# A change to a kernel

A Trainium2 kernel in raw Bass. Each change is traced through the code before it is run; then its result is given, and at the end why.

## The inputs

From the reference program:

~~~python
D_MODEL = 1024
BATCH = 1
SEQ = 512
DEPTH = 2
N_A_LAYERS = DEPTH // 2
N_B_LAYERS = DEPTH - N_A_LAYERS
D_FF = 2816
RWKV_HEAD = 64
RWKV_HEADS = D_MODEL // RWKV_HEAD
LORA_DECAY = 64
LORA_AAA = 64
LORA_GATE = 160
RWKV_LN_EPS = 64e-5
N_SHIFT_MIX = 6
DIFF_HEAD = 64
DIFF_HEADS = D_MODEL // (2 * DIFF_HEAD)
DIFF_V_HEAD = 2 * DIFF_HEAD
Q_BLOCK = 128
NORM_EPS = 1e-6
SUBLN_EPS = 1e-5
DEPTH_2 = 1
GRID_W = 64
CTX_LEN = 256
MLA_HEADS = 8
MLA_NOPE = 64
MLA_ROPE = 32
MLA_V = 64
Q_LORA = 256
KV_LORA = 128
MLA_WIDTH = MLA_HEADS * MLA_V
NA_HEADS = 8
NA_DIM = 64
NA_KR = 8
NA_KC = 16
NA_WIDTH = NA_HEADS * NA_DIM
ROPE_THETA = 10000.0
EPS = 1e-6
KV_SPLITS = (KV_LORA, MLA_ROPE, NA_WIDTH, NA_WIDTH)
Q_SPLITS = (Q_LORA, MLA_WIDTH, NA_WIDTH, NA_WIDTH, D_MODEL, D_MODEL)
KV_COLS = KV_LORA + MLA_ROPE + 2 * NA_WIDTH
IN_WIDTH = KV_COLS + Q_LORA + MLA_WIDTH + 2 * NA_WIDTH + 2 * D_MODEL
_drawn_inputs = setup_inputs
def setup_inputs(seed=0):
    out = dict(first_inputs(seed))
    for name, value in second_inputs(seed + 1).items():
        if name != "x":
            out[name + "_2"] = value
    return out
def setup_inputs(seed=0):
    import zlib
    import numpy as np
    out = dict(_drawn_inputs(seed))
    spreads = {}
    factors = {'ffn_norm': 3.217,
     'mix_norm': 4.511,
     'rwkv_w1': 8.0,
     'rwkv_w2': 8.0,
     'rwkv_a0': 4.823,
     'rwkv_k_k': 64.0,
     'rwkv_k_a': 8.0,
     'rwkv_ln_g': 53.89,
     'rwkv_ln_b': 50.595,
     'kv_norm': 6.767,
     'k_norm': 8.0,
     'diff_q_norm': 8.0,
     'diff_subln': 64.0,
     'ctx_2': 7.004,
     'c_ctx_2': 2.956,
     'b_mod_2': 8.0,
     'norm_g_2': 8.0,
     'g_cq_2': 8.0,
     'w_uq_2': 6.849,
     'g_ckv_2': 8.0,
     'rpb_2': 64.0}
    for name, (base, spread) in spreads.items():
        noise = np.random.default_rng([zlib.crc32(name.encode()), seed]).standard_normal(out[name].shape)
        drawn = base * np.exp(spread * noise) if base else spread * noise
        out[name] = __import__('jax').numpy.asarray(drawn.astype(out[name].dtype))
    for name, factor in factors.items():
        out[name] = (out[name] * factor).astype(out[name].dtype)
    return out
~~~

## The kernel

This version passes the check below. Parts that the changes do not touch are left out, as marked.

~~~python
import math
from contextlib import ExitStack
import numpy as np
import concourse.bass as bass
from concourse import mybir
F32 = mybir.dt.float32
F32R = mybir.dt.float32r
ALU = mybir.AluOpType
ACT = mybir.ActivationFunctionType
AX_X = mybir.AxisListType.X
P = 128
C = 1024
# ... lines 13 to 32 left out
MISC_BANK, TURNING = 7, 7
# ... lines 34 to 78 left out
def program(nc, I, K, out):
    with ExitStack() as ctx:
# ... lines 81 to 165 left out
        def take_bank():
            b = next_bank[0]
            next_bank[0] = (b + 1) % TURNING
# ... lines 169 to 246 left out
        def block_done(made, ids):
            for uid in ids[:-1]:
                dense_done.expect(("unit", uid))
            for j in made[:-1]:
                dense_done.expect(("job", j))
            dense_done.expect(("job", made[-1]), ("unit", ids[-1]))
        def add_jobs_of(name, part, bi):
            made = add_jobs((name, "up", part), bi, "dve", 4)
            block_done(made, layer[name, "up", part][bi])
        add_jobs("in", 0, "dve", 4)
        add_jobs("in", 1, "dve", 4)
        feed_plan("in")
        operand_plan("ffn00")
        rms_plan("ffn00")
        ffn_signals("ffn00", True)
        feed_plan("ffn00")
        rms_plan("mix")
        MIXES = ("w1", "a1", "g1", "r", "k", "v")
        mixed_made = signal("mixed_made", [(n, k) for n in MIXES for k in range(KC)])
        lora_done = signal("lora_done", [(n, k) for n in MIXES[:3] for k in range(KC)])
        add_jobs("lora", 0, "act", 4)
        for s, n in enumerate(MIXES[3:]):
            operand_plan(n)
            add_dense(("rkv", s), "act")
        close("rkv")
        LORA2 = ("w2", "a2", "g2")
        def wkv_steps(half):
            return ((["lora"] if half == 0 else []) + ["decay", "norm", "keys", "terms", "pairs"]
                    + [(s, lv) for lv in range(5) for s in "xd"] + ["refine", "full", "w", "gh", "z"]
                    + [("s", c) for c in ((1, 2, 3) if half == 0 else (0, 1, 2))] + ["out", "var", "y"])
        def wkv_uses(half):
            use = [("lw", "act", "za"), ("la", "act", "a"), ("lg", "act", "g")] if half == 0 else []
            use += [("kk", "dve", "n2"), ("mq0", "dve", "mq0"), ("mq1", "dve", "mq1"), ("bx0", "dve", "sd0"),
                    ("bx1", "dve", "sd1")]
            for lv in range(5):
                use.append((f"x{lv}", "dve", f"xm{lv}"))
                use += ([("nq0", "dve", "nq0"), ("nq1", "dve", "nq1")] if lv == 0 else
                        [(f"tr{lv}", "act", f"tr{lv}")])
                use += [(f"t{lv}", "act", f"it{lv}"), (f"i{lv}", "act", f"ii{lv}")]
            use += [("rx", "dve", "rx"), ("nv", "dve", "nv"), ("full", "act", "full"), ("w", "act", "w"),
                    ("bon", "dve", "bonus"), ("gh0", "dve", "gh0"), ("gh1", "dve", "gh1"), ("z", "dve", "z")]
            use += [(f"s{c}", "dve", f"s{c}") for c in ((1, 2, 3) if half == 0 else (0, 1, 2))]
            return use + [("out", "dve", "yc"), ("yt", "act", "yl")]
        def step_of(use):
            if use in ("lw", "la", "lg"):
                return "lora"
            if use in ("mq0", "mq1", "bx0", "bx1"):
                return "pairs"
            if use in ("nq0", "nq1"):
                return "x", 0
            if use[0] == "x" or use[:2] == "tr":
                return "x", int(use[-1])
            if use[0] == "s":
                return "s", int(use[1])
            if use[0] in "ti" and use[1:].isdigit():
                return "d", int(use[1])
            return {"kk": "decay", "rx": "refine", "nv": "refine", "full": "full", "w": "w", "bon": "gh", "gh0": "gh",
                    "gh1": "gh", "z": "z", "out": "out", "yt": "y"}[use]
        def wkv_done(half):
            act = (["za", "a", "g"] if half == 0 else []) + ["sq", "ep", "en", "ea", "root", "mh"]
            dve = (["lw"] if half == 0 else []) + ["cs", "cl", "n2", "rn", "am", "k2", "kk", "ma", "ka", "mb",
                                                    "mk", "mr", "mq0", "mq1", "sd0", "sd1", "ml"]
            for lv in range(5):
                act += ([f"tr{lv}"] if lv else []) + [f"ii{lv}", f"it{lv}"]
                dve += [f"xm{lv}"] + (["nq0", "nq1"] if lv == 0 else [])
            act += ["full", "w", "var", "std", "yl"]
            dve += ["rx", "nv", "bonus0", "bonus", "gh0", "gh1", "z"]
            dve += ["s0", "s1", "s2", "s3"] if half == 0 else ["s0", "s1", "s2"]
            dve += ["sum", "mean", "yc", "vsum", "rstd", "yn", "y1", "y"]
            pool = ["b2", "k3", "mi", "inv", "invt", "g", "clear"] + (["sb0"] if half else [])
            return [u[0] for u in wkv_uses(half) if u[0] != "bx0"], act, dve, pool
        WKV_ITEMS = [(m, half) for m in range(KC) for half in range(2)]
        lane_of = {item: i % WKV_LANES for i, item in enumerate(WKV_ITEMS)}
        WKV_ORDER, turns = [], []
        for lane in range(WKV_LANES):
            mine = [(lane, *item, step) for item in WKV_ITEMS if lane_of[item] == lane for step in wkv_steps(item[1])]
            turns.append([None] * (lane * WKV_SKEW) + mine)
        for i in range(max(len(t) for t in turns)):
            WKV_ORDER += [t[i] for t in turns if i < len(t) and t[i]]
        wkv_bank, wkv_before, held, turn = {}, {}, {}, 0
# ... lines 327 to 333 stand in the diff
        for lane in range(WKV_LANES):
            for item in WKV_ITEMS:
                if lane_of[item] == lane:
                    for s, names in zip((lane_pe, lane_act, lane_dve, lane_pool), wkv_done(item[1])):
                        for name in names:
                            s[lane].expect((*item, name))
        def done_in(signals, m, half, event):
            return signals[lane_of[m, half]].at((m, half, event))
        def lane_before(m, half):
            i = WKV_ITEMS.index((m, half)) - WKV_LANES
            return done_in(lane_dve, *WKV_ITEMS[i], "y") if i >= 0 else None
        close("wkv")
        operand_plan("y")
        add_dense("rwkv_o", "dve")
        feed_plan("rwkv_o")
        operand_plan("ffn01")
        rms_plan("ffn01")
        ffn_signals("ffn01", True)
        feed_plan("ffn01")
        operand_plan("kv")
        rms_plan("kv")
        add_dense("keys", "dve")
        add_dense("values", "dve", n=TB)
        operand_plan("ffn10")
        ffn_signals("ffn10", False)
        feed_plan("ffn10")
        operand_plan("q")
        rms_plan("q")
        add_dense("q", "dve")
        close("q")
        DIFF_STEPS = 5 * TB + 3
        DIFF_ORDER = woven(DIFF_HEADS, DIFF_STEPS, LANES, True)
        diff_last = {}
        for h, lane, s in DIFF_ORDER:
            tb, s = divmod(s, 5) if s < 5 * TB else (TB, s - 5 * TB)
            if s == 0 and tb < TB:
                lane_pe[lane].expect(("s", h, tb, 0))
                lane_pe[lane].expect(("s", h, tb, 1))
                lane_dve[lane].expect(("bias", h, tb, 0))
                lane_dve[lane].expect(("bias", h, tb, 1))
            elif s == 1 and tb < TB:
                for c in range(2):
                    lane_dve[lane].expect(("max", h, tb, c))
                    lane_act[lane].expect(("exp", h, tb, c))
            elif s == 2 and tb < TB:
                lane_dve[lane].expect(("p", h, tb))
            elif s == 3 and tb < TB:
                lane_pe[lane].expect(("turn", h, tb))
                lane_act[lane].expect(("turned", h, tb))
            elif s == 4 and tb < TB:
                lane_pe[lane].expect(("o", h, tb))
                lane_act[lane].expect(("o", h, tb))
            elif s == 0:
                lane_act[lane].expect(("sq", h))
                lane_act[lane].expect(("root", h))
                lane_dve[lane].expect(("rstd", h))
            elif s == 1:
                lane_dve[lane].expect(("normed", h))
                lane_pe[lane].expect(("out", h))
            diff_last[h] = lane
        for h in range(DIFF_HEADS):
            op_hi.expect(("diff_o", h))
            op_lo.expect(("diff_o", h))
        diff_prev = {h: next((g for g in range(h - 1, -1, -1) if diff_last[g] == diff_last[h]), None)
                     for h in range(DIFF_HEADS)}
        close("diff")
        add_dense("diff_o", "dve")
        feed_plan("diff_o")
        operand_plan("ffn11")
        rms_plan("ffn11")
        ffn_signals("ffn11", True)
        feed_plan("ffn11")
        rms_plan("mod")
        close("ffn11")
        mod_done = signal("mod_rows_pe", [(bi, ui) for bi in range(6) for ui in range(4)])
        mod_rows = signal("mod_rows_kept", range(6))
        feed_plan("ctx")
        rms_plan("ctx")
        operand_plan("h")
        operand_plan("hc")
# ... lines 414 to 428 left out
        def attention_plan(name):
            for hd, lane, s in ATTN_ORDER:
# ... lines 431 to 438 left out
                elif s == 2:
                    lane_dve[lane].expect((name, "rs", hd, tb))
                    lane_pe[lane].expect((name, "turn", hd, tb))
# ... lines 442 to 485 left out
        ps = ctx.enter_context(nc.psum_tensor("banks", [P, 8, T], F32))
# ... lines 487 to 612 left out
        two_ident = op[1][:, 2, 0:P]
# ... lines 614 to 658 left out
        def pe_program(pe):
# ... lines 660 to 694 left out
                                    mm = nc.tensor.matmul(o, l, r, start=first and t == 0 and job["opens"],
                                                          stop=last and t == 2, **skip)
                            if uid == ids[-1]:
                                mm.then_inc(*dense_done.by(("job", j)))
                            elif j == made[-1]:
                                mm.then_inc(*dense_done.by(("unit", uid)))
                        if hook:
                            hook(bi, ui)
            def rms_pass(name, fed, free, tiles=KC, w=T):
                pe.wait_ge(*summed.at((fed, tiles - 1)))
                pe.wait_ge(*free)
                nc.tensor.matmul(ps[:, MISC_BANK, 0:w], ones[:, :], sq_sum[:, 0:w], start=True,
                                 stop=True).then_inc(*rms_sum.by(name))
            def ffn(name, fed=None, free=None):
                def first_sums(bi, ui):
                    if fed and bi == 0 and ui == 2:
                        rms_pass(name, fed, free)
                for part, (f0, f1) in enumerate(FFN_PARTS):
                    dense_pass((name, "up", part), op, lambda k: op_lo.at((name, k)),
                               spans=[(i * P, P) for i in range(4)], hook=None if part else first_sums)
                    dense_pass((name, "down", part), hidden[name][:2], lambda k: hidden_lo.at((name, f0 + k)))
            def head_sums(kind, i, free):
                pe.wait_ge(*head_sq.at((kind, i)))
                pe.wait_ge(*free)
                nc.tensor.matmul(ps[:, MISC_BANK], headsum[:, :], sq[:, i % 2], start=True,
                                 stop=True).then_inc(*head_sum.by((kind, i)))
            pe.wait_ge(*consts_in.last())
            pe.wait_ge(*constants_made.at(0))
            pe.wait_ge(*packs_in.last())
            for i in range(2):
                mm = nc.tensor.transpose(ps[:, MISC_BANK, i * P:(i + 1) * P], packs[:, i], ident[:, :])
            mm.then_inc(*packs_turned.by(0))
            for k in range(KC):
                job = block_jobs["in", k // 4][k % 4]
                for before in jobs[job]["before"]:
                    pe.wait_ge(*emptied_at(before))
                pe.wait_ge(*x_in[k // 4].at(0))
                for tb in range(TB):
                    mm = nc.tensor.transpose(ps[:, jobs[job]["bank"], tb * P:(tb + 1) * P],
                                             x_rows[:, tb, k * P:(k + 1) * P], ident[:, :])
                mm.then_inc(*x_turned.by(k))
            ffn("ffn00", "in", vectors_ready.at(0))
            rms_pass("mix", "ffn00", rms_root.at("ffn00"))
            for n, outs in (("w1", ((0, 0, 64, 0),)), ("a1", ((1, 0, 64, 64),)), ("g1", ((2, 0, 128, 0), (3, 128, 160, 0)))):
                for uid in layer[n][0]:
                    u = units[uid]
                    pe.wait_ge(*arrived[u["ring"]].at(uid))
                    for kk in range(u["nk"]):
                        k = u["k0"] + kk
                        pe.wait_ge(*mixed_made.at((n, k)))
                        for i, c0, c1, p0 in outs:
                            job = jobs[block_jobs["lora", 0][i]]
                            if k == 0:
                                for before in job["before"]:
                                    pe.wait_ge(*emptied_at(before))
                            mm = nc.tensor.matmul(ps[p0:p0 + c1 - c0, job["bank"]], ring_raw[:, u["ring"], kk, c0:c1],
                                                  mixed[:, k % 4], start=k == 0, stop=k == KC - 1)
                        mm.then_inc(*lora_done.by((n, k)))
            for s, n in enumerate(MIXES[3:]):
                dense_pass(("rkv", s), op, lambda k: op_lo.at((n, k)))
            fence("rkv")
            pe.wait_ge(*wkv_ready.at(0))
            pe.wait_ge(*masks_in.last())
            pe.wait_ge(*x_spilled.at(0))
            for lane, m, half, step in WKV_ORDER:
                L = Lane(lane, m, half)
                by_pe, by_act, by_dve, by_pool = lane_pe[lane], lane_act[lane], lane_dve[lane], lane_pool[lane]
                def bank(use):
                    prior = wkv_before[m, half, use]
                    if prior:
                        emptier, key = prior
                        pe.wait_ge(*emptier.at(key))
                    return wkv_bank[m, half, use]
                def at(event):
                    return m, half, event
                def pairs(lhs, use):
                    for e in range(2):
                        b, h0 = bank(f"{use}{e}"), e * HEAD
                        for tb in range(2):
                            mm = nc.tensor.matmul(ps[:, b, tb * 256:(tb + 1) * 256],
# ... lines 775 to 780 stand in the diff
                        for j, (uid, rhs) in enumerate(zip(ids, rows)):
                            u = units[uid]
                            p0, n = u["base"], u["part"]
                            pe.wait_ge(*arrived[u["ring"]].at(uid))
                            mm = nc.tensor.matmul(ps[:, b], ring_raw[p0:p0 + n, u["ring"], 0, 0:P], rhs[p0:p0 + n, :],
                                                  start=j == 0, stop=j == len(ids) - 1)
                        mm.then_inc(*by_pe.by(at(use)))
                elif step == "decay":
                    b = bank("kk")
                    pe.wait_ge(*by_act.at(at("sq")))
                    nc.tensor.matmul(ps[:, b, 0:HT], headsum[:, :], L.t[7], start=True,
                                     stop=True).then_inc(*by_pe.by(at("kk")))
                elif step == "pairs":
                    pe.wait_ge(*by_dve.at(at("mr")))
                    pairs(L.bt, "mq")
                    for e in range(2):
                        b, h0 = bank(f"bx{e}"), e * HEAD
                        for tb in range(2):
                            mm = nc.tensor.matmul(ps[:, b, tb * P:(tb + 1) * P], L.ar[h0:h0 + HEAD, tb, 0, :],
                                                  L.bt[h0:h0 + HEAD, tb * P:(tb + 1) * P], start=True, stop=True)
                    mm.then_inc(*by_pe.by(at("bx1")))
                elif step[0] == "x":
                    lv = step[1]
                    b = bank(f"x{lv}")
                    if lv == 0:
                        pe.wait_ge(*by_act.at(at("mh")))
                        pe.wait_ge(*by_pool.at(at("inv")))
                    else:
                        pe.wait_ge(*by_act.at(at(f"ii{lv - 1}")))
                    for p in range(4):
                        mm = nc.tensor.matmul(ps[:, b, p * P:(p + 1) * P], L.mh[:, p], L.inv[:, p], start=True, stop=True)
                    mm.then_inc(*by_pe.by(at(f"x{lv}")))
                    if lv == 0:
                        pairs(L.kt, "nq")
                    else:
                        src = (L.ar[:, :, 0, :], blocks(L.t[0]), blocks(L.t[1]), blocks(L.v))[lv - 1]
                        b = bank(f"tr{lv}")
                        if lv == 2:
                            pe.wait_ge(*by_pool.at(at("b2")))
                        if lv == 3:
                            pe.wait_ge(*by_pool.at(at("k3")))
                        for tb in range(2):
                            mm = nc.tensor.transpose(ps[:, b, tb * P:(tb + 1) * P], src[:, tb], ident[:, :])
                        mm.then_inc(*by_pe.by(at(f"tr{lv}")))
                elif step[0] == "d":
                    lv = step[1]
                    b = bank(f"t{lv}")
                    if lv == 0:
                        pe.wait_ge(*by_pool.at(at("invt")))
                    else:
                        pe.wait_ge(*by_act.at(at(f"it{lv - 1}")))
                    pe.wait_ge(*by_dve.at(at(f"xm{lv}")))
                    for p in range(4):
                        mm = nc.tensor.matmul(ps[:, b, p * P:(p + 1) * P], L.xm[:, p], L.inv_t[:, p], start=True, stop=True)
                    mm.then_inc(*by_pe.by(at(f"t{lv}")))
                    b = bank(f"i{lv}")
                    for p in range(4):
                        mm = nc.tensor.matmul(ps[:, b, p * P:(p + 1) * P], L.inv_t[:, p], L.xm[:, p], start=True, stop=True)
                    mm.then_inc(*by_pe.by(at(f"i{lv}")))
                elif step == "refine":
                    b = bank("rx")
                    pe.wait_ge(*by_act.at(at("ii4")))
                    pe.wait_ge(*by_dve.at(at("ml")))
                    for p in range(4):
                        for part in (L.mh, L.ml):
                            mm = nc.tensor.matmul(ps[:, b, p * P:(p + 1) * P], part[:, p], L.inv[:, p],
                                                  start=part is L.mh, stop=part is L.ml)
                    mm.then_inc(*by_pe.by(at("rx")))
                    b = bank("nv")
                    pe.wait_ge(*by_dve.at(at("nq1")))
                    pe.wait_ge(*by_act.at(at("tr4")))
                    for p in range(4):
                        e, tb = p // 2, p % 2
                        mm = nc.tensor.matmul(ps[:, b, p * HEAD:(p + 1) * HEAD], L.nq[:, p, 0, :],
                                              L.vn[:, tb, e * HEAD:(e + 1) * HEAD], start=True, stop=True)
                    mm.then_inc(*by_pe.by(at("nv")))
                elif step == "full":
                    b = bank("full")
                    pe.wait_ge(*by_act.at(at("it4")))
                    pe.wait_ge(*by_dve.at(at("rx")))
                    for p in range(4):
                        mm = nc.tensor.matmul(ps[:, b, p * P:(p + 1) * P], L.xm[:, p], L.inv_t[:, p], start=True, stop=True)
                    mm.then_inc(*by_pe.by(at("full")))
                elif step == "w":
                    b = bank("w")
                    pe.wait_ge(*by_act.at(at("full")))
                    pe.wait_ge(*by_dve.at(at("nv")))
                    for p in range(4):
                        mm = nc.tensor.matmul(ps[:, b, p * P:(p + 1) * P], L.full[:, p], L.av[:, p], start=True, stop=True)
                    mm.then_inc(*by_pe.by(at("w")))
                elif step == "gh":
                    b = bank("bon")
                    pe.wait_ge(*by_dve.at(at("bonus0")))
                    nc.tensor.matmul(ps[:, b, 0:HT], headsum[:, :], L.t[6], start=True,
                                     stop=True).then_inc(*by_pe.by(at("bon")))
                    for j in range(2):
                        b, j0 = bank(f"gh{j}"), j * HEAD
                        if j == 0:
                            pe.wait_ge(*by_act.at(at("w")))
                        for tb in range(2):
                            for e in range(2):
                                h0, p = e * HEAD, 2 * e + tb
                                nc.tensor.matmul(ps[h0:h0 + HEAD, b, tb * HEAD:(tb + 1) * HEAD],
                                                 L.w[j0:j0 + HEAD, p, 0:HEAD], L.bn[j0:j0 + HEAD, tb, h0:h0 + HEAD],
                                                 start=True, stop=True)
                        for tb in range(2):
                            for e in range(2):
                                h0, p = e * HEAD, 2 * e + tb
                                o = ps[h0:h0 + HEAD, b, P + tb * HEAD:P + (tb + 1) * HEAD]
                                nc.tensor.matmul(o, L.bn[j0:j0 + HEAD, tb, h0:h0 + HEAD], L.w[j0:j0 + HEAD, p, HEAD:P],
                                                 start=True, stop=False)
                                mm = nc.tensor.matmul(o, L.kn[j0:j0 + HEAD, tb, h0:h0 + HEAD],
                                                      L.vn[j0:j0 + HEAD, tb, h0:h0 + HEAD], start=False, stop=True)
                        mm.then_inc(*by_pe.by(at(f"gh{j}")))
                elif step == "z":
                    b = bank("z")
                    for p in range(4):
                        e, tb = p // 2, p % 2
                        mm = nc.tensor.matmul(ps[e * HEAD:(e + 1) * HEAD, b, tb * P:(tb + 1) * P], L.w[:, p, 0:HEAD],
                                              L.mq[:, p, 1, :], start=True, stop=True)
                    mm.then_inc(*by_pe.by(at("z")))
                elif step[0] == "s":
                    c = step[1]
                    b = bank(f"s{c}")
                    if c == 0:
                        pe.wait_ge(*by_pool.at(at("sb0")))
                        pe.wait_ge(*by_dve.at(at("gh1")))
                    else:
                        pe.wait_ge(*by_dve.at(at(f"s{c - 1}")))
                    nc.tensor.matmul(ps[:, b, 0:P], L.gbd[:, c], L.sbd[:, c], start=True,
                                     stop=True).then_inc(*by_pe.by(at(f"s{c}")))
                elif step == "out":
                    b, opened = bank("out"), False
                    for tb in range(2):
                        for e in range(2):
                            p = 2 * e + tb
                            o = ps[:, b, tb * P + e * HEAD:tb * P + (e + 1) * HEAD]
                            nc.tensor.matmul(o, L.mq[:, p, 1, :], L.w[:, p, HEAD:P], start=not opened, stop=False,
                                             skip_group_check=True)
                            opened = True
                            nc.tensor.matmul(o, L.nq[:, p, 1, :], L.vn[:, tb, e * HEAD:(e + 1) * HEAD], start=False,
                                             stop=False, skip_group_check=True)
                    pe.wait_ge(*by_dve.at(at("s3" if half == 0 else "s2")))
                    for c in range(4):
                        if c or half:
                            j0 = (c % 2) * CHUNK
                            mm = nc.tensor.matmul(ps[j0:j0 + CHUNK, b, (c // 2) * P:(c // 2 + 1) * P],
                                                  L.t[3][:, c * CHUNK:(c + 1) * CHUNK], L.sbd[:, c], start=False,
                                                  stop=c == 3, skip_group_check=True)
                    mm.then_inc(*by_pe.by(at("out")))
                elif step == "y":
                    b = bank("yt")
                    pe.wait_ge(*by_dve.at(at("yn")))
                    for tb in range(2):
                        mm = nc.tensor.transpose(ps[:, b, tb * P:(tb + 1) * P], L.t[1][:, tb * P:(tb + 1) * P], ident[:, :])
                    mm.then_inc(*by_pe.by(at("yt")))
            fence("wkv")
            dense_pass("rwkv_o", op, lambda k: op_lo.at(("y", k)))
            ffn("ffn01", "rwkv_o", rms_root.at("mix"))
            def first_keys(bi, ui):
                if bi == 0 and ui == 2:
                    rms_pass("kv", "ffn01", rms_root.at("ffn01"))
                    pe.wait_ge(*rms_ready.at("kv"))
                    for tb in range(TB):
                        mm = nc.tensor.matmul(ps[:, MISC_BANK, tb:tb + 1], rstd[0:1, tb * P:(tb + 1) * P], ones[0:1, 0:1],
                                              start=True, stop=True)
                    mm.then_inc(*rcol_turned.by(0))
                elif bi == 1:
                    head_sums("k", ui, head_root.at(("k", ui - 1)) if ui else rcol_ready.at(0))
            def later_keys(bi, ui):
                if bi == 0:
                    head_sums("k", 4 + ui, head_root.at(("k", 3 + ui)))
            dense_pass("keys", op, lambda k: op_lo.at(("kv", k)), hook=first_keys)
            dense_pass("values", op, lambda k: op_lo.at(("kv", k)), natural=True, hook=later_keys)
            ffn("ffn10")
            def first_queries(bi, ui):
                if bi == 0 and ui == 2:
                    rms_pass("q", "ffn10", head_root.at(("k", 7)))
                elif bi == 0 and ui == 3:
                    pe.wait_ge(*lam_in.at(0))
                    pe.wait_ge(*rms_root.at("q"))
                    nc.tensor.matmul(ps[:, MISC_BANK, 0:256], ones[0:1, :], lam[0:1, 0:256], start=True,
                                     stop=True).then_inc(*lam_sum.by(0))
                elif bi == 1:
                    head_sums("q", ui, head_root.at(("q", ui - 1)) if ui else lam_dots.at("read"))
            dense_pass("q", op, lambda k: op_lo.at(("q", k)), hook=first_queries)
            for i in range(4, KC):
                head_sums("q", i, head_root.at(("q", i - 1)))
            fence("q")
            pe.wait_ge(*head_done.at(("q", KC - 1)))
            for h, lane, s in DIFF_ORDER:
                A, B, g = 2 * lane, 2 * lane + 1, diff_prev[h]
                tb, s = divmod(s, 5) if s < 5 * TB else (TB, s - 5 * TB)
                n = (tb + 1) * P
                if tb < TB and s == 0:
                    for c, b in ((0, A), (1, B)):
                        if tb:
                            pe.wait_ge(*lane_act[lane].at(("o" if c else "turned", h, tb - 1)))
                        elif g is not None and c == 0:
                            pe.wait_ge(*op_lo.at(("diff_o", g)))
                        r0 = c * HEAD
                        nc.tensor.matmul(ps[:, b, 0:n], q[r0:r0 + HEAD, h, tb * P:(tb + 1) * P], kT[r0:r0 + HEAD, h, 0:n],
                                         start=True, stop=True).then_inc(*lane_pe[lane].by(("s", h, tb, c)))
                elif tb < TB and s == 3:
                    pe.wait_ge(*lane_dve[lane].at(("p", h, tb)))
                    for kt in range(tb + 1):
                        mm = nc.tensor.transpose(ps[:, A, kt * P:(kt + 1) * P], S[:, lane, 0, kt * P:(kt + 1) * P], ident[:, :])
                    mm.then_inc(*lane_pe[lane].by(("turn", h, tb)))
                elif tb < TB and s == 4:
                    pe.wait_ge(*lane_act[lane].at(("turned", h, tb)))
                    for kt in range(tb + 1):
                        mm = nc.tensor.matmul(ps[:, B, 0:P], aT[:, lane, kt * P:(kt + 1) * P], V[:, kt, h * P:(h + 1) * P],
                                              start=kt == 0, stop=kt == tb)
                    mm.then_inc(*lane_pe[lane].by(("o", h, tb)))
                elif tb == TB and s == 1:
                    pe.wait_ge(*lane_dve[lane].at(("normed", h)))
                    for i in range(TB):
                        mm = nc.tensor.transpose(ps[:, A, i * P:(i + 1) * P], O[:, lane, i], ident[:, :])
                    mm.then_inc(*lane_pe[lane].by(("out", h)))
            fence("diff")
            pe.wait_ge(*op_lo.at(("diff_o", DIFF_HEADS - 1)))
            dense_pass("diff_o", op, lambda k: op_lo.at(("diff_o", k)))
            ffn("ffn11", "diff_o", head_root.at(("q", KC - 1)))
            fence("ffn11")
            rms_pass("mod", "ffn11", rms_root.at("ffn11"))
            pe.wait_ge(*sc_ready.at(0))
            for bi, ids in enumerate(layer["mod"]):
                if bi == 2:
                    pe.wait_ge(*ctx_in.at(0))
                    for k in range(KC):
                        if k >= 4:
                            pe.wait_ge(*ctx_kept.at(k - 4))
                        for tb in range(CTX // P):
                            mm = nc.tensor.transpose(ps[:, 2 + k % 4, tb * P:(tb + 1) * P], c_in[:, tb, k * P:(k + 1) * P],
                                                     ident[:, :])
                        mm.then_inc(*ctx_turned.by(k))
                elif bi == 3:
                    rms_pass("ctx", "ctx", rms_root.at("mod"), w=CTX)
                if bi >= 2:
# ... lines 1020 to 1038 left out
            nc.tensor.matmul(ps[0:QK, MISC_BANK], swap[NOPE:QK, :], ka[NOPE:QK, 0, 0:T], start=True,
# ... lines 1040 to 1048 left out
            def swaps(bi, ui):
                for i in range(4):
# ... lines 1051 to 1053 left out
                    nc.tensor.matmul(ps[0:QK, MISC_BANK], swap[:, :], qa[:, hd], start=True,
                                     stop=True).then_inc(*q_swapped.by(hd))
            dense_pass("uq", cq, lambda k: op_lo.at(("cq", k)), spans=[(i * QK, QK) for i in range(4)], hook=swaps)
            def attention(name, scores, value, prev_ready):
                probs_, turned_ = probs[name]
                for hd, lane, s in ATTN_ORDER:
# ... lines 1060 to 1071 left out
                    elif s == 2:
# ... lines 1073 to 1076 left out
                        mm.then_inc(*lane_pe[lane].by((name, "turn", hd, tb)))
# ... lines 1078 to 1121 left out
        def act_program(act):
# ... lines 1123 to 1156 left out
            def root(name, dst, free=None, channels=C, w=T):
# ... lines 1158 to 1160 left out
                nc.scalar.activation(dst, ps[:, MISC_BANK, 0:w], ACT.Sqrt, bias=eps[:, EPS_NORM:EPS_NORM + 1],
# ... lines 1162 to 1200 left out
            def head_sqrt(kind, i, free):
# ... lines 1202 to 1204 left out
                nc.scalar.activation(kv_tmp[:, :], ps[:, MISC_BANK], ACT.Sqrt, bias=eps[:, EPS_NORM:EPS_NORM + 1],
# ... lines 1206 to 1242 left out
            for lane, m, half, step in WKV_ORDER:
# ... lines 1244 to 1246 left out
                def bank(use):
                    return wkv_bank[m, half, use]
# ... lines 1249 to 1375 left out
            for h, lane, s in DIFF_ORDER:
# ... lines 1377 to 1385 left out
                elif tb < TB and s == 3:
                    act.wait_ge(*lane_pe[lane].at(("turn", h, tb)))
# ... lines 1388 to 1473 left out
            def attention(name, scale):
                probs_, turned_ = probs[name]
                for hd, lane, s in ATTN_ORDER:
# ... lines 1477 to 1483 left out
                    elif s == 3 and tb % 2:
                        act.wait_ge(*lane_pe[lane].at((name, "turn", hd, tb)))
# ... lines 1486 to 1546 left out
        def dve_program(dve):
# ... lines 1548 to 1643 left out
            nc.vector.tensor_copy(vecs[:, :], ps[:, MISC_BANK, 0:2 * P]).then_inc(*vectors_ready.by(0))
# ... lines 1645 to 1697 left out
            nc.vector.tensor_scalar(two_ident, ident[:, :], 2.0, None, ALU.mult).then_inc(*wkv_ready.by(0))
# ... lines 1699 to 1702 left out
            for lane, m, half, step in WKV_ORDER:
# ... lines 1704 to 1707 left out
                def bank(use):
                    return wkv_bank[m, half, use]
                def at(event):
                    return m, half, event
                def masked_pairs(use, dst, e):
                    dve.wait_ge(*by_pe.at(at(f"{use}{e}")))
                    nc.vector.tensor_tensor(dst[:, 2 * e:2 * e + 2],
                                            ps[:, bank(f"{use}{e}")].rearrange("p (q a t) -> p q a t", q=2, a=2),
                                            masks[:, :, :].unsqueeze(1).broadcast_to([P, 2, 2, P]),
# ... lines 1717 to 1754 left out
                elif step == "pairs":
                    masked_pairs("mq", L.mq, 0)
                    masked_pairs("mq", L.mq, 1)
                    for e in range(2):
                        dve.wait_ge(*by_pe.at(at("bx1")))
                        nc.vector.tensor_tensor(L.inv[:, 2 * e:2 * e + 2], blocks(ps[:, bank(f"bx{e}"), 0:HT]),
                                                seed[:, 0].unsqueeze(1).broadcast_to([P, 2, P]),
# ... lines 1762 to 1764 left out
                elif step[0] == "x":
# ... lines 1766 to 1769 left out
                    nc.vector.tensor_tensor(L.xm, blocks(ps[:, bank(f"x{lv}")]),
                                            level[:, lv].unsqueeze(1).broadcast_to([P, 4, P]),
# ... lines 1772 to 1775 left out
                elif step == "refine":
                    dve.wait_ge(*by_pe.at(at("rx")))
                    nc.vector.scalar_tensor_tensor(out=L.xm, in0=blocks(ps[:, bank("rx")]), scalar=-1.0,
                                                   in1=f32(two_ident).unsqueeze(1).broadcast_to([P, 4, P]), op0=ALU.mult,
# ... lines 1780 to 1815 left out
                elif step == "out":
# ... lines 1817 to 1824 left out
                    nc.vector.tensor_tensor(heads_(L.t[1]), heads_(ps[:, b, 0:HT]),
                                            sm[:, 4:8].unsqueeze(2).broadcast_to([P, 4, HEAD]),
                                            ALU.add).then_inc(*by_dve.by(at("yc")))
                elif step == "var":
# ... lines 1829 to 1833 left out
                    nc.vector.tensor_tensor(heads_(L.t[1]), heads_(L.t[1]),
                                            sm[:, 8:12].unsqueeze(2).broadcast_to([P, 4, HEAD]),
# ... lines 1836 to 1870 left out
            for bi, ids in enumerate(layer["keys"]):
                for ui, uid in enumerate(ids):
                    convert(uid)
                    if bi == 0 and ui == 2:
                        inverse("kv", rstd[:, :])
                        dve.wait_ge(*rcol_turned.at(0))
                        nc.vector.tensor_copy(rcol[:, :], ps[:, MISC_BANK, 0:TB]).then_inc(*rcol_ready.by(0))
# ... lines 1878 to 1912 left out
            for bi, ids in enumerate(layer["q"]):
                for ui, uid in enumerate(ids):
# ... lines 1915 to 1917 left out
                    elif bi == 0 and ui == 3:
                        dve.wait_ge(*lam_sum.at(0))
                        nc.vector.tensor_copy(lam[:, 0:256], ps[:, MISC_BANK, 0:256]).then_inc(*lam_dots.by("read"))
# ... lines 1921 to 2011 left out
            nc.vector.tensor_tensor(mod[:, :, :], ps[:, 6, 0:48].rearrange("p (i j) -> p i j", j=2),
                                    vecs[:, nb:nb + 24].unsqueeze(2).broadcast_to([P, 24, 2]),
                                    ALU.add).then_inc(*mod_ready.by("mod"))
            dve.wait_ge(*mod_ready.at("mod"))
            nc.vector.scalar_tensor_tensor(out=gain[:, :, :], in0=mod[:, KC:2 * KC, :], scalar=1.0,
                                           in1=vecs[:, ng:ng + KC].unsqueeze(2).broadcast_to([P, KC, 2]),
# ... lines 2018 to 2037 left out
            nc.vector.tensor_tensor(o_mla[rows, 1, :], ps[rows, MISC_BANK], sinm[rows, :], ALU.mult).then_inc(*kr_sin.by(0))
# ... lines 2039 to 2068 left out
            for bi, ids in enumerate(layer["uq"]):
                for uid in ids:
                    convert(uid)
                for hd in range(4 * bi, 4 * bi + 4):
                    s = small[0:QK, hd % 2]
                    dve.wait_ge(*q_swapped.at(hd))
                    nc.vector.tensor_tensor(s, ps[0:QK, MISC_BANK], sinm[:, :], ALU.mult).then_inc(*q_sin.by(hd))
# ... lines 2076 to 2079 left out
            def attention(name, o_all, scale):
                turned_ = probs[name][1]
                for hd, lane, s in ATTN_ORDER:
# ... lines 2083 to 2105 left out
                    elif s == 3 and tb % 2 == 0:
                        dve.wait_ge(*lane_pe[lane].at((name, "turn", hd, tb)))
# ... lines 2108 to 2173 left out
        def pool_program(pool):
# ... lines 2175 to 2185 left out
            i4 = ident[:, :].unsqueeze(1).broadcast_to([P, 4, P])
            for lane, m, half, step in WKV_ORDER:
# ... lines 2188 to 2191 left out
                if step == "pairs":
                    pool.wait_ge(*by_dve.at(at("mb")))
                    pool.wait_ge(*by_act.at(at("ea")))
                    nc.gpsimd.tensor_tensor(chunks(L.t[0]), chunks(L.bt), L.last.broadcast_to([P, 4, CHUNK]),
                                            ALU.mult).then_inc(*by_pool.by(at("b2")))
                    pool.wait_ge(*by_dve.at(at("mk")))
                    nc.gpsimd.tensor_tensor(chunks(L.t[1]), chunks(L.kt), L.last.broadcast_to([P, 4, CHUNK]),
# ... lines 2199 to 2204 left out
                    nc.gpsimd.tensor_tensor(L.inv_t, L.mq[:, :, 0, :], seed[:, 1].unsqueeze(1).broadcast_to([P, 4, P]),
                                            ALU.mult).then_inc(*by_pool.by(at("invt")))
                elif step == "full":
                    pool.wait_ge(*by_dve.at(at("nv")))
                    nc.gpsimd.tensor_tensor(L.gbd, ident[:, :].unsqueeze(1).broadcast_to([P, 4, P]),
                                            L.last.broadcast_to([P, 4, P]), ALU.mult).then_inc(*by_pool.by(at("g")))
# ... lines 2211 to 2223 left out
            for hd in range(NA_HEADS):
                s = hd % LANES
                pool.wait_ge(*bias_in[s].at((hd, 1)))
                nc.gpsimd.tensor_tensor(bias[:, s], bias[:, s], wmask[:, :].unsqueeze(1).broadcast_to([P, NA_OFF, GRID_W]),
# ... lines 2228 to 2345 left out
def tables():
# ... lines 2347 to 2357 left out
    t["run"] = f(np.broadcast_to(np.arange(T // 2) % CHUNK != 0, (P, T // 2)))
    d = np.arange(T)[None, :] - (T - P) - i
    t["dist"] = f(np.where(d > 0, NEG, d))
    half = ROPE // 4
# ... lines 2362 to 2374 left out
    t.update(cos=cos, sin=sin, swap=swap)
# ... lines 2376 to 2412 left out
~~~

## The check

Each version is built for the chip and then run in the instruction-level simulator with its race detector on. The run must end, and the outputs must be finite and agree with the reference within bounds. A version can fail by a data race, a semaphore race, a deadlock, NaN or inf, wrong values, a read of memory that it has not written, or a refusal by the build. The simulator fills memory that was never written with NaN and refuses most reads of bytes that still belong to an earlier tile. The race detector takes semaphore waits and drains, with what follows from them, as order. Queue order serves between TensorE's matmuls and transposes, except in the row-tile case below; on another engine it does not order a compute instruction's write after an earlier compute instruction's read, whatever the distance. It also counts as data races, when nothing orders them, two engines on one PSUM bank and 32-partition quadrant, reads included; two matmuls from different row tiles of one tiling mode into one bank and quadrant; and two Pool instructions in which different Q7 cores both read or both write the same 16 partitions, the cores being counted from each operand's start partition. A wait on an engine's compute instruction covers its earlier compute instructions. Most reads of SBUF or PSUM bytes last written under another tensor's name are refused, padding included.

## Change 1, to the kernel above

~~~diff
--- before.py
+++ after.py
@@ -327,7 +327,7 @@
         for lane, m, half, step in WKV_ORDER:
             for use, who, event in wkv_uses(half):
                 if step_of(use) == step:
-                    wkv_bank[m, half, use] = b = turn % 8
+                    wkv_bank[m, half, use] = b = turn % TURNING
                     wkv_before[m, half, use] = held.get(b)
                     held[b] = (lane_act if who == "act" else lane_dve)[lane], (m, half, event)
                     turn += 1
@@ -775,6 +775,8 @@
                                                   lhs[h0:h0 + HEAD, tb * P:(tb + 1) * P], L.ar[h0:h0 + HEAD, tb, :, :],
                                                   start=True, stop=True)
                         mm.then_inc(*by_pe.by(at(f"{use}{e}")))
+                nc.tensor.matmul(ps[:, MISC_BANK], two_ident, two_ident.unsqueeze(1).broadcast_to([P, 4, P]), start=True,
+                                 stop=True)
                 if step == "lora":
                     for use, name, rows in (("lw", "w2", lora[0:1]), ("la", "a2", lora[0:1]), ("lg", "g2", lora[1:3])):
                         b, ids = bank(use), layer[name, m][0]
~~~

### Trace

1. Hunk by hunk.
 - Hunk 1: `wkv_bank[...] = b = turn % TURNING`. The WKV uses rotate over banks 0 to 6 rather than 0 to 7. `wkv_before` and `held` change with it.
 - Hunk 2: each `WKV_ORDER` trip on TensorE gains one matmul into bank 7, `ps[:, MISC_BANK]`. It reads `two_ident` (`op[1][:, 2, 0:P]`) as both operands, waits on nothing and increments nothing.

2. Rotation by hand. In the first trip, step "lora" takes lw, la and lg: turns 0, 1, 2, banks 0, 1, 2, prior None. Turn 6 takes bank 6. Turn 7 now takes bank 0 and waits for the event of turn 0 (`za`), where it formerly took bank 7 freely. Turn 8 takes bank 1 and waits for `a`. Every consumer reads its bank through `wkv_bank[m, half, use]`, so reader and writer agree.

3. Can a seven-deep rotation deadlock? A use waits on the emptier seven uses back. The largest step is "pairs" with four uses (mq0, mq1, bx0, bx1); "x",0 has three and "gh" three. `sd0` waits for `bx1`, so bx0 is held until the step's fourth matmul group, and still no use in that step waits for another use of it. The printed DVE evacuations for pairs, x, refine and out sit in their own steps, and all engines walk the same `WKV_ORDER`. A prior seven back therefore lies in an earlier step, whose evacuation needs no later PE step on the printed lines. Some ACT and DVE bodies are left out; `wkv_uses` names their events, such as `n2`, `g` and `bonus`. No PE use lies in "norm", "keys" or "terms".

4. First bank 7 write. Who read it before? DVE copied `vecs`, and ACT's `root` read the "mix" sum. PE passed `mixed_made.at((n, k))` for every n and k; mixed data needs the inverse RMS and hence that root. The new matmul also follows `fence("rkv")`. The old turn 7 wrote this bank behind the same waits, and the new first write comes earlier, on the first trip, but still after the `mixed_made` waits. Ordered.

5. Bank 7 during and after WKV. With modulus 7 no WKV result lands there. Among successive new matmuls the writer is TensorE alone, with 128 rows each time, so no row tiles differ. The first later user is `rms_pass("kv", ...)` or the one in `ffn("ffn01", "rwkv_o", rms_root.at("mix"))`; the latter comes first, a full-row start=True matmul in PE order. Its reader waits on `rms_sum`, and that wait covers the earlier dummies.

6. Accumulation. The Trainium skill's PSUM page states that a first matmul clears bits only in its own bank. Bank 7 holds no open group, and the split groups of "refine", "gh" and "out" are all inside one step, after the insertion. `mm` is not rebound, so no increment moves to the dummy.

7. Operand legality. The stationary is [128, 128] and the moving operand is [128, 4, 128], 512 columns, exactly one fp32 bank. The 2-D output against 3-D moving form matches `pairs`, where a 256-column output meets `L.ar[..., tb, :, :]`. `f32(two_ident)` on DVE indicates that the stored type is the reduced matmul type, and both operands share it. The skill's PSUM page gives one bank as the matmul output limit, which is met. Values are 4 on diagonals: finite.

8. Is `two_ident` written before the first read? `nc.vector.tensor_scalar(two_ident, ...)` increments `wkv_ready`, and PE runs `pe.wait_ge(*wkv_ready.at(0))` before the loop. Yes.

9. Is it overwritten too early? Previously the last reader was DVE in the last "refine"; now PE reads until the last "y" trip. Refine of m=7 already needs the bytes, so "y" outputs of m=2 cannot go there mid-loop. The open window is from the last refine to the last "y". A later writer is the operand fill for `("y", 2)` in `op[1]`, on left-out lines. If it follows the loop on DVE or ACT, that engine has gone through the last `yl`, which needs `yt`; the last dummy precedes the `yt` transposes in PE order, so the wait covers it. Only an unseen writer on another engine, or one started between those steps, would break this.

10. Weighing. Nothing printed fails. The riskiest access is PE's late read of `two_ident`, closed by the chain `yt` to `yl` to `y` ahead of the operand fill, with the fill lines themselves left out. The first bank 7 write is closed by `mixed_made`. The forecast is a pass, with a small remainder on a data race over `op[1][:, 2]`.

Verdict before the run: it passes the check (chance of passing: 86 in 100).

### Result

The version passed the check. It also gave the right result on a Trainium2 chip.

## Why change 1 passed

A near version failed with a data race:

~~~text
RaceCondition: Single-core race (core 0)
WRITE(operand_lo) without proper synchronization with prior op READ(operand_lo) which is PE instruction #5028, but this WRITE is only synchronized with PE instructions through #5027.
Prior Instruction I-18103 :  PE Matmult out=[dt.float32@banks_set+3584:[[4096, 128], [1, 512]]] in=[dt.float32r@operand_lo_set+1024:[[4096, 128], [0, 4], [1, 128]], dt.float32r@operand_lo_set+1024:[[4096, 128], [1, 128]]] start_tensor_calc=True stop_tensor_calc=True tile_size=(128, 128) tile_position=(0, 0) 
[cut]
~~~

From that version to this one:

~~~diff
--- before.py
+++ after.py
@@ -776,4 +776,6 @@
                                                   start=True, stop=True)
                         mm.then_inc(*by_pe.by(at(f"{use}{e}")))
+                nc.tensor.matmul(ps[:, MISC_BANK], two_ident, two_ident.unsqueeze(1).broadcast_to([P, 4, P]), start=True,
+                                 stop=True)
                 if step == "lora":
                     for use, name, rows in (("lw", "w2", lora[0:1]), ("la", "a2", lora[0:1]), ("lg", "g2", lora[1:3])):
@@ -935,6 +937,4 @@
                         mm = nc.tensor.transpose(ps[:, b, tb * P:(tb + 1) * P], L.t[1][:, tb * P:(tb + 1) * P], ident[:, :])
                     mm.then_inc(*by_pe.by(at("yt")))
-                nc.tensor.matmul(ps[:, MISC_BANK], two_ident, two_ident.unsqueeze(1).broadcast_to([P, 4, P]), start=True,
-                                 stop=True)
             fence("wkv")
             dense_pass("rwkv_o", op, lambda k: op_lo.at(("y", k)))
~~~

The added matmul reads `two_ident`, which is `op[1][:, 2, 0:P]`, on every trip of `WKV_ORDER`, and it increments nothing. The easiest place to break is after the last trip, when those operand bytes are written again. Here the matmul stands before the step's branches, so on the last trip it precedes the transposes that carry `mm.then_inc(*by_pe.by(at("yt")))`. By the check's rule, a wait on an engine's compute instruction covers its earlier compute instructions, so a writer ordered after that `yt` is also ordered after the read.

The near version issues the same matmul after the `yt` increment. Its message names PE instruction #5028, a read of `operand_lo` at offset 1024 into `banks` at 3584, which is bank 7. The write was synchronised only through #5027. Likely #5027 is the last `yt` transpose and the writer is the operand fill for `("y", 2)`; the message names neither and the fill's lines are left out.

Bank 7 itself is kept safe by `turn % TURNING`, which limits WKV results to banks 0 to 6. The `mixed_made` waits come before the loop and order the earlier "mix" read of that bank. `pe.wait_ge(*wkv_ready.at(0))` orders the first read of `two_ident` after its write.

The trace in hindsight. Step 9 decided it: it found the late TensorE read of `two_ident` and the `yt` wait that covers it because the matmul is issued earlier. The near version's message confirms that this was the real hazard. Step 4 overstates its waits: the printed TensorE lines wait on `mixed_made` only for "w1", "a1" and "g1", not for every n in `MIXES`; its conclusion needs no more than those. Step 9 rested on the left-out operand fill and `yl` lines, and step 3 partly on left-out ACT and DVE bodies. The pass settles both doubts for this version: no unordered writer was reported and the seven-bank rotation did not deadlock. It does not show the fill's exact lines. Step 4's chain from `mixed_made` back to the root also goes through lines that are left out.

To carry over. When a matmul without an increment is added to a loop, check that a later TensorE increment, one that the next writer of its operand bytes waits for, follows it on the last trip too.
